# A change to a kernel

A Trainium2 kernel in Tile. Each change is traced through the code before it is run; then its result is given, and at the end why.

## The inputs

From the reference program:

~~~python
D_MODEL = 1024
BATCH = 1
SEQ = 256
DEPTH = 2
GRID_W = 64
CTX_LEN = 256
EPS = 1e-6
N_MOD = 9
D_FF = 2816
CONV_A_W = 256
CONV_A_K = 3
SGU_W = 256
SGU_GROUPS = 4
SGU_GROUP_W = SGU_W // SGU_GROUPS
CHUNK = 128
DA_HEADS = 4
DA_HEAD_DIM = 64
DA_W = DA_HEADS * 2 * DA_HEAD_DIM
ROPE_BASE = 10000.0
ROPE_NF = DA_HEAD_DIM // 4
Q_BLOCK = 128
CONF_W = 256
CONF_K = 31
N_BRANCH = 4
A_OFF = 0
B_OFF = A_OFF + 3 * CONV_A_W
Q_OFF = B_OFF + 2 * SGU_W
K_OFF = Q_OFF + DA_W
V_OFF = K_OFF + DA_W
D_OFF = V_OFF + DA_W
G_OFF = D_OFF + 2 * CONF_W
IN_COLS = G_OFF + N_BRANCH * D_MODEL
kernel_name = "hybrid_gated_mixers_dit_block"
_drawn_inputs = setup_inputs
def setup_inputs(seed: int = 0) -> dict:
    key = jax.random.key(seed)
    ks = iter(jax.random.split(key, 32))
    def nrm(shape, scale):
        return scale * jax.random.normal(next(ks), shape, jnp.float32)
    L, D = DEPTH, D_MODEL
    return {
        "x": nrm((BATCH, SEQ, D), 1.0),
        "c": nrm((BATCH, D), 1.0),
        "ctx": nrm((BATCH, CTX_LEN, D), 1.0),
        "c_ctx": nrm((D,), 1.0),
        "w_ada": nrm((L, D, N_MOD * D), 0.5 * D ** -0.5),
        "b_ada": nrm((L, N_MOD * D), 0.02),
        "norm_g": 1.0 + nrm((L, 3, D), 0.02),
        "ffn1_w1": nrm((L, D, D_FF), D ** -0.5),
        "ffn1_w3": nrm((L, D, D_FF), D ** -0.5),
        "ffn1_w2": nrm((L, D_FF, D), D_FF ** -0.5),
        "ffn2_w1": nrm((L, D, D_FF), D ** -0.5),
        "ffn2_w3": nrm((L, D, D_FF), D ** -0.5),
        "ffn2_w2": nrm((L, D_FF, D), D_FF ** -0.5),
        "w_in": nrm((L, D, IN_COLS), D ** -0.5),
        "conv_a_w": nrm((L, CONV_A_K, CONV_A_W), CONV_A_K ** -0.5),
        "w_a_out": nrm((L, CONV_A_W, D), CONV_A_W ** -0.5),
        "sgu_w": nrm((L, SGU_GROUPS, CHUNK, CHUNK), CHUNK ** -0.5),
        "sgu_b": nrm((L, SGU_GROUPS, CHUNK), 0.02),
        "w_b_out": nrm((L, SGU_W, D), SGU_W ** -0.5),
        "lam_p": nrm((L, 4, DA_HEAD_DIM), 0.1),
        "subln_g": 1.0 + nrm((L, 2 * DA_HEAD_DIM), 0.02),
        "w_c_out": nrm((L, DA_W, D), DA_W ** -0.5),
        "conf_dw": nrm((L, CONF_K, CONF_W), CONF_K ** -0.5),
        "conf_db": nrm((L, CONF_W), 0.02),
        "conf_ln_g": 1.0 + nrm((L, CONF_W), 0.02),
        "conf_ln_b": nrm((L, CONF_W), 0.02),
        "w_d_out": nrm((L, CONF_W, D), CONF_W ** -0.5),
        "w_o": nrm((L, D, D), D ** -0.5),
        "final_g": 1.0 + nrm((D,), 0.02),
    }
def setup_inputs(seed=0):
    import zlib
    import numpy as np
    out = dict(_drawn_inputs(seed))
    spreads = {}
    factors = {'norm_g': 4.042,
     'sgu_b': 41.232,
     'lam_p': 8.0,
     'subln_g': 64.0,
     'conf_db': 55.934,
     'conf_ln_g': 64.0,
     'conf_ln_b': 64.0,
     'final_g': 7.633}
    for name, (base, spread) in spreads.items():
        noise = np.random.default_rng([zlib.crc32(name.encode()), seed]).standard_normal(out[name].shape)
        drawn = base * np.exp(spread * noise) if base else spread * noise
        out[name] = jnp.asarray(drawn.astype(out[name].dtype))
    for name, factor in factors.items():
        out[name] = (out[name] * factor).astype(out[name].dtype)
    return out
~~~

## The kernel

This version passes the check below. Parts that the changes do not touch are left out, as marked.

~~~python
import itertools
from contextlib import ExitStack
import numpy as np
import concourse.bass as bass
import concourse.tile as tile
from concourse import mybir
from concourse._compat import with_exitstack
from concourse.masks import make_identity
F32 = mybir.dt.float32
F32R = mybir.dt.float32r
BF16 = mybir.dt.bfloat16
I32 = mybir.dt.int32
AF = mybir.ActivationFunctionType
ALU = mybir.AluOpType
PSUM = bass.MemoryType.PSUM
P = 128
D = 1024
KD = D // P
SEQ = 256
T = 2 * SEQ
DEPTH = 2
D_FF = 2816
KF = D_FF // P
CW = 256
CONF_K = 31
PAD = CONF_K // 2
HEADS = 4
EPS = 1e-6
AHEAD, NRAW, NW, NA = 30, 3, 3, 36
CONV = {1: 10, 2: 12}
RS = -8192.0
ADA_LATE = 100
DLAG = 2
ADA_FROM = 3
KEEP_LATE = 200
SUBS = ((0, 8), (8, 16), (16, 22))
GC = float(np.sqrt(2.0 / np.pi))
LAM_INIT = [0.8 - 0.6 * float(np.exp(-0.3 * l)) for l in range(DEPTH)]
X_ = slice(0, SEQ)
C_ = slice(SEQ, T)
ALL = slice(0, T)
def f32(ap):
    return ap.bitcast(F32)
@with_exitstack
def backbone(ctx: ExitStack, tc: tile.TileContext, a: dict, out: bass.AP):
    nc = tc.nc
    LO = nc.vector
    V, S, G, PE = nc.vector, nc.scalar, nc.gpsimd, nc.tensor
    cst = ctx.enter_context(tc.tile_pool(name="cst", bufs=1))
    act = ctx.enter_context(tc.tile_pool(name="act", bufs=1))
    wts = ctx.enter_context(tc.tile_pool(name="wts", bufs=1))
    tmp = ctx.enter_context(tc.tile_pool(name="tmp", bufs=1))
    sml = ctx.enter_context(tc.tile_pool(name="sml", bufs=1))
    psm = ctx.enter_context(tc.tile_pool(name="psm", bufs=3, space=PSUM))
    psx = ctx.enter_context(tc.tile_pool(name="psx", bufs=4, space=PSUM))
    pst = ctx.enter_context(tc.tile_pool(name="pst", bufs=1, space=PSUM))
    n_ = [0]
    def nm(s):
        n_[0] += 1
        return f"{s}_{n_[0]}"
    def T2(dt=F32, tag="t2", bufs=6):
        return tmp.tile([P, T] if dt is not BF16 else [P, 2, T], dt, tag=tag, bufs=bufs, name=nm(tag))
    def A2(dt=F32R):
        return act.tile([P, T], dt, tag="a2", bufs=NA, name=nm("a2"))
    def small(shape, dt=F32, tag="s", bufs=4):
        return sml.tile(shape, dt, tag=tag, bufs=bufs, name=nm(tag))
    def pmm():
        return psm.tile([P, T], F32, tag="mm", name=nm("mm"))
    def pax():
        return psx.tile([P, T], F32, tag="ax", name=nm("ax"))
    def pstat():
        return pst.tile([P, T], F32, tag="st", name=nm("st"))
    ident = cst.tile([P, P], F32, name="ident")
    make_identity(nc, ident)
    ones = cst.tile([P, 1], F32, name="ones")
    G.memset(ones, 1.0)
    cs = cst.tile([P, KD, 2], F32, name="cs")
    nc.sync.dma_start(cs, a["cs"])
    X = [act.tile([P, T], F32, tag="X", bufs=KD, name=f"X{k}") for k in range(KD)]
    for k in range(KD):
        nc.sync.dma_start(X[k], a["xT"][k])
    def cload(name, shape):
        t = cst.tile(shape, F32, name=f"c_{name}")
        G.dma_start(t, a[name])
        return t
    b_ada = cload("b_ada", [P, DEPTH, 72, 2])
    norm_g = cload("norm_g", [P, DEPTH, 3, KD, 2])
    final_g = cload("final_g", [P, KD])
    final_s = cst.tile([P, KD], F32, name="final_s")
    rope = cload("rope", [P, 2, SEQ])
    conv_a = cload("conv_a", [P, DEPTH, 2, 3])
    conf_dw = cload("conf_dw", [P, DEPTH, 2, CONF_K])
    conf_v = cload("conf_v", [P, DEPTH, 3, 2])
    subln = cload("subln", [P, DEPTH])
    s32 = cst.tile([P, KD, 32], F32, name="s32")
    G.memset(s32, 0.0)
    th = small([P, KD, 2], tag="sc")
    S.activation(th, cs, AF.Tanh, scale=0.5)
    V.tensor_scalar(th, th, 0.5, 0.5, ALU.mult, ALU.add)
    V.tensor_tensor(s32[:, :, 0:2], th, cs, ALU.mult)
    s_b = cst.tile([P, 2, D], F32, name="s_b")
    def silu_b():
        nc.sync.dma_start(s_b, a["cs_b"])
        for s in range(2):
            for o in range(0, D, T):
                th = T2()
                S.activation(th, s_b[:, s, o:o + T], AF.Tanh, scale=0.5)
                V.tensor_scalar(th, th, 0.5, 0.5, ALU.mult, ALU.add)
                V.tensor_tensor(s_b[:, s, o:o + T], th, s_b[:, s, o:o + T], ALU.mult)
    nlam = cst.tile([P, DEPTH], F32, name="nlam")
    sg = cst.tile([P, DEPTH], F32, name="sg")
    def constants():
        lam_p = T2().rearrange("p (l i d) -> p l i d", l=DEPTH, i=4)
        G.dma_start(lam_p, a["lam_p"])
        lt = T2()[:, :DEPTH * 128].rearrange("p (l i d) -> p l i d", l=DEPTH, i=2)
        V.tensor_tensor(lt, lam_p[:, :, 0::2, :], lam_p[:, :, 1::2, :], ALU.mult)
        ls = small([P, DEPTH, 2], tag="ls", bufs=1)
        V.tensor_reduce(ls, lt, mybir.AxisListType.X, ALU.add)
        S.activation(ls, ls, AF.Exp)
        V.tensor_tensor(nlam, ls[:, :, 1], ls[:, :, 0], ALU.subtract)
        for l in range(DEPTH):
            V.tensor_scalar(nlam[:, l:l + 1], nlam[:, l:l + 1], -LAM_INIT[l], None, ALU.add)
            V.tensor_scalar(sg[:, l:l + 1], subln[:, l:l + 1], 1 - LAM_INIT[l], None, ALU.mult)
        V.tensor_scalar(final_s, final_g, 1.0 / RS, None, ALU.mult)
    mods = [cst.tile([P, 72, 2], F32, name=f"mod{l}") for l in range(DEPTH)]
    nrm_a = [[cst.tile([P, KD, 2], F32, name=f"na{l}{i}") for i in range(3)] for l in range(DEPTH)]
    nrm_b = lambda l, i: mods[l][:, 3 * i * KD:(3 * i + 1) * KD, :]
    gate = [[cst.tile([P, KD, 2], F32, name=f"gt{l}{i}") for i in range(3)] for l in range(DEPTH)]
    def raw_load(src, n):
        r = wts.tile([P, 2048], F32, tag="raw", bufs=NRAW, name=nm("raw"))
        with tc.high_priority(offset=AHEAD):
            nc.sync.dma_start(r[:, :n], src)
        return r
    class Weights(list):
        wide = 1024
    def split_to(hi, lo, r, o, n, prio=AHEAD):
        with tc.high_priority(offset=prio):
            S.copy(hi[:, :n], r[:, o:o + n])
            V.tensor_tensor(lo[:, :n], r[:, o:o + n], f32(hi[:, :n]), ALU.subtract)
        return hi, lo
    def split(r, o, n):
        hi = wts.tile([P, 1024], F32R, tag="whi", bufs=NW, name=nm("whi"))
        lo = wts.tile([P, 1024], F32R, tag="wlo", bufs=NW, name=nm("wlo"))
        return Weights([split_to(hi, lo, r, o, n)])
    kept = {}
    def keep(key, src, n=2048):
        r = raw_load(src, n)
        for o in range(0, n, 1024):
            w = Weights(split_to(A2(), A2(), r, x, T, -KEEP_LATE) for x in range(o, o + 1024, T))
            w.wide = T
            kept.setdefault(key, []).append(w)
    def pair(key, src):
        if key in kept:
            return kept[key]
        r = raw_load(src, 2048)
        return [split(r, 0, 1024), split(r, 1024, 1024)]
    def mm3(ps, lhs, rhs, start, stop):
        (lh, ll), (rh, rl) = lhs, rhs
        PE.matmul(ps, lh, rh, start=start, stop=False)
        PE.matmul(ps, lh, rl, start=False, stop=False)
        PE.matmul(ps, ll, rh, start=False, stop=stop)
    def wk(w, k, n=P):
        i, o = divmod(k * n, w.wide)
        return tuple(x[:, o:o + n] for x in w[i])
    def cols(t, c):
        return t[0][:, c], t[1][:, c]
    def mods_ready(l, j, k):
        i, what = divmod(j, 3)
        v = mods[l][:, j * KD + k.start:j * KD + k.stop, :]
        if what == 1:
            V.scalar_tensor_tensor(nrm_a[l][i][:, k, :], v, 1.0, norm_g[:, l, i, k, :], ALU.add, ALU.mult)
            V.tensor_scalar(nrm_a[l][i][:, k, :], nrm_a[l][i][:, k, :], 1.0 / RS, None, ALU.mult)
        elif what == 2:
            V.tensor_scalar(gate[l][i][:, k, :], v, 1.0 if i == 1 else 0.25, None, ALU.mult)
    def ada_steps(l, js):
        for j in js:
            for k in range(KD):
                m = j * KD + k
                if k % 2 == 0:
                    r = raw_load(a["w_ada"][l, m // 2], 2048)
                with tc.high_priority(offset=-ADA_LATE):
                    for s in range(2):
                        junk = T2(BF16)
                        V.tensor_tensor_reduce(out=junk.rearrange("p a b -> p (a b)"),
                                               in0=r[:, k % 2 * 1024:(k % 2 + 1) * 1024], in1=s_b[:, s, :], scale=1.0,
                                               scalar=0.0, op0=ALU.mult, op1=ALU.add,
                                               accum_out=mods[l][:, m, s:s + 1])
                yield
            v = mods[l][:, j * KD:(j + 1) * KD, :]
            V.tensor_tensor(v, v, b_ada[:, l, j * KD:(j + 1) * KD, :], ALU.add)
            mods_ready(l, j, slice(0, KD))
    def ada_first(k):
        r = raw_load(a["w_ada0"][k], 2048)
        ps = pax()
        for kk in range(KD):
            j = kk % 4
            PE.matmul(ps[32 * j:32 * j + 32, :256], s32[:, kk, :], r[:, kk * 256:(kk + 1) * 256],
                      start=kk < 4, stop=kk >= 4)
        sb = T2()
        S.copy(sb[:, :256], ps[:, :256])
        pt = pax()
        for b in range(2):
            PE.transpose(pt[:, b * P:(b + 1) * P], sb[:, b * P:(b + 1) * P], ident)
        m = small([P, 2, 2], tag="m0")
        V.tensor_reduce(m, pt[:, :256].rearrange("p (b j x) -> p b x j", b=2, j=4)[:, :, 0:2, :],
                        mybir.AxisListType.X, ALU.add)
        o = mods[0][:, 0:16, :].rearrange("p (j k) s -> p j k s", j=2)[:, :, k, :]
        V.tensor_tensor(o, m, b_ada[:, 0, 0:16, :].rearrange("p (j k) s -> p j k s", j=2)[:, :, k, :], ALU.add)
        mods_ready(0, 1, slice(k, k + 1))
    def rsqrt(v, n):
        i = small([P, n], I32, tag=f"ri{n}")
        y = small([P, n], I32, tag=f"ry{n}")
        V.tensor_scalar(i, v.bitcast(I32), 1, None, ALU.logical_shift_right)
        V.tensor_scalar(y, i, -1.0, 1597463007.0, ALU.mult, ALU.add)
        y = y.bitcast(F32)
        for s in (3.0, 12.0, 768.0):
            t = small([P, n], tag=f"rt{n}")
            y2 = small([P, n], tag=f"rv{n}")
            if n <= 2:
                for x in range(n):
                    c = slice(x, x + 1)
                    V.scalar_tensor_tensor(t[:, c], y[:, c], v[:, c], y[:, c], ALU.mult, ALU.mult)
                for x in range(n):
                    c = slice(x, x + 1)
                    V.scalar_tensor_tensor(y2[:, c], t[:, c], s, y[:, c], ALU.subtract, ALU.mult)
            else:
                V.tensor_tensor(t, y, y, ALU.mult)
                V.tensor_tensor(t, t, v, ALU.mult)
                V.scalar_tensor_tensor(y2, t, s, y, ALU.subtract, ALU.mult)
            y = y2
        return y
    def bcast(ps, col):
        PE.matmul(ps, col.to_broadcast([P, P]), ident, start=True, stop=True)
    sq_acc = {}
    def square_in(m, c):
        key = c.start
        if key not in sq_acc:
            sq_acc[key] = tmp.tile([P, SEQ], F32, tag="ssq", bufs=2, name=nm("ssq"))
            S.activation(sq_acc[key], X[m][:, c], AF.Square)
            return
        sq = T2()
        S.activation(sq[:, :SEQ], X[m][:, c], AF.Square)
        V.tensor_tensor(sq_acc[key], sq[:, :SEQ], sq_acc[key], ALU.add)
    rms_out = []
    def rms(c, acc=None):
        if acc is None:
            acc = sq_acc.pop(c.start)
        nt = (c.stop - c.start) // P
        ps = pstat()
        for t in range(nt):
            PE.matmul(ps[:, t:t + 1], acc[:, t * P:(t + 1) * P], ones, start=True, stop=True)
        v = small([P, nt], tag="ms")
        V.tensor_scalar(v, ps[:, :nt], 1.0 / D, EPS, ALU.mult, ALU.add)
        y = rsqrt(v, nt)
        yield
        pb = pax()
        for t in range(nt):
            bcast(pb[:, t * P:(t + 1) * P], y[:, t:t + 1])
        rms_out.append(pb[:, :nt * P])
    def modulate(l, i, c, h, rb, k):
        s = c.start // SEQ
        t = T2()
# ... lines 263 to 266 left out
    def modulated(l, i, c, h):
        yield from rms(c)
        rb = rms_out.pop()
        for k in range(KD):
            modulate(l, i, c, h, rb, k)
    def h_tiles():
        return [tuple(act.tile([P, T], F32R, tag=f"h{x}", bufs=KD, name=nm("h" + x)) for x in "hl")
                for k in range(KD)]
    def residual(m, ps, l, i, c):
        for s in range(c.start // SEQ, c.stop // SEQ):
            xs = slice(s * SEQ, (s + 1) * SEQ)
            V.scalar_tensor_tensor(X[m][:, xs], ps[:, s * SEQ - c.start:(s + 1) * SEQ - c.start],
                                   gate[l][i][:, m, s:s + 1], X[m][:, xs], ALU.mult, ALU.add)
    def halves(c):
        return [slice(o, o + SEQ) for o in range(c.start, c.stop, SEQ)]
    pend = []
    def later(g):
        pend.append(g)
        return g
    def tick():
        for g in list(pend):
            try:
                next(g)
            except StopIteration:
                pend.remove(g)
    def settle(g):
        while g in pend:
            try:
                next(g)
            except StopIteration:
                pend.remove(g)
    def order(ms, c, front=0, back=0):
        if c.stop - c.start == SEQ:
            return [(m, c, True) for m in ms]
        x, y = halves(c)
        f, b = ms[:front], ms[len(ms) - back:]
        def apart(one):
            return [(m, x, True) for m in one] + [(m, y, m != one[-1]) for m in one[::-1]]
        return apart(f) + [(m, c, True) for m in ms[front:len(ms) - back]] + apart(b)
    class Norms:
        def __init__(self, l, i):
            self.l, self.i, self.h, self.g = l, i, None, {}
            self.left = {0: KD, SEQ: KD}
        def add(self, m, c):
            for hh in halves(c):
                square_in(m, hh)
                self.left[hh.start] -= 1
                if not self.left[hh.start]:
                    self.g[hh.start] = later(self.make(hh))
        def make(self, hh):
            self.h = self.h or h_tiles()
            return modulated(self.l, self.i, hh, self.h)
        def need(self, c):
            for hh in halves(c):
                if hh.start in self.g:
                    settle(self.g[hh.start])
            return self.h
    class Final(Norms):
        def __init__(self):
            self.h, self.g, self.left = None, {}, {0: KD}
        def make(self, c):
            yield from rms(c)
            rb = rms_out.pop()
            for k in range(KD):
                t = T2()
                V.scalar_tensor_tensor(t[:, c], X[k][:, c], final_s[:, k:k + 1], rb, ALU.mult, ALU.mult)
                nc.sync.dma_start(out[k], t[:, c])
    def swiglu(ps, g, cc):
        m = cc.stop - cc.start
        t = T2()
        S.activation(t[:, :m], ps[0][:, :m], AF.Tanh, scale=0.5)
        u = T2()
        V.scalar_tensor_tensor(u[:, :m], t[:, :m], 1.0, ps[0][:, :m], ALU.add, ALU.mult)
        V.tensor_tensor(u[:, :m], u[:, :m], ps[1][:, :m], ALU.mult)
        S.copy(g[0][:, cc], u[:, :m])
        V.tensor_tensor(g[1][:, cc], u[:, :m], f32(g[0][:, cc]), ALU.subtract)
    def ffn(l, f, src, c, nxt, ada=(), first=None, ahead=()):
        i = 2 * f
        ada = iter(ada)
        for lo_j, hi_j in SUBS:
            g = {}
            js = list(range(lo_j, hi_j))
            if lo_j == 0 and first is not None:
                g = first()
                js = js[len(g):]
            g.update({j: (A2(), A2()) for j in js})
            for j, cc, fresh in order(js, c, front=2 if lo_j == 0 and first is None else 0):
                h = src.need(cc)
                if fresh:
                    w = pair(("ffn", j), a["ffn_a"][l, f, j])
                m = cc.stop - cc.start
                ps = []
                for y in range(2):
                    q = pmm()
                    for k in range(KD):
                        mm3(q[:, :m], wk(w[y], k), cols(h[k], cc), k == 0, k == KD - 1)
                    ps.append(q)
                    if first is not None or j >= ADA_FROM or lo_j:
                        next(ada, None)
                swiglu(ps, g[j], cc)
                if kept and cc.stop == c.stop and j == (0 if c == ALL else 1):
                    kept.clear()
                tick()
                if hi_j == KF and j >= hi_j - len(ahead):
                    ahead[j - hi_j]()
            nk = hi_j - lo_j
            last = hi_j == KF
            for n, (m, cc, fresh) in enumerate(order(list(range(KD)), c, back=4 if last else 0)):
                if fresh:
                    r = raw_load(a["ffn_b"][l, f, m][:, lo_j * P:hi_j * P], nk * P)
                    w = split(r, 0, nk * P)
                q = pmm()
                for k in range(nk):
                    mm3(q[:, :cc.stop - cc.start], wk(w, k), cols(g[lo_j + k], cc), k == 0, k == nk - 1)
                residual(m, q, l, i, cc)
                if last:
                    nxt.add(m, cc)
                else:
                    next(ada, None)
                tick()
        for _ in ada:
            pass
    def to_hl(src, n=T):
        hi, lo = A2(), A2()
        S.copy(hi[:, :n], src)
        V.tensor_tensor(lo[:, :n], src, f32(hi[:, :n]), ALU.subtract)
        return hi, lo
    def mix(l, nrm, c, nxt, ahead=()):
        n = c.stop - c.start
        ns = n // SEQ
        nt = n // P
        halves_c = halves(c)
        h = nrm.need(X_)
        W = SEQ + 2 * PAD
        def v3(x):
            return x[:, :n].rearrange("p (s t) -> p s t", t=SEQ)
        def feat(w, cc=c):
            nrm.need(cc)
            q = pmm()
            m = cc.stop - cc.start
            for k in range(KD):
                mm3(q[:, :m], wk(w, k), cols(h[k], cc), k == 0, k == KD - 1)
            return q
        def half(src, i):
            r = raw_load(src[:, 1024 * i:1024 * (i + 1)], 1024)
            return split(r, 0, 1024)
        cos, sin = rope[:, 0, :], rope[:, 1, :]
        swap = list(range(16, 32)) + list(range(16))
        def rotary(f, ps):
            S.copy(f, ps)
            rot = T2()
            V.stream_shuffle(rot[:, X_], f, swap)
            V.tensor_tensor(rot[:, X_], rot[:, X_], sin, ALU.mult)
            V.tensor_tensor(f, f, cos, ALU.mult)
            V.tensor_tensor(f, rot[:, X_], f, ALU.add)
        class Head:
            def __init__(self, hd):
                self.hd = hd
                self.q = [(A2(), A2()) for _ in range(2)]
                for m in range(2):
                    for x in self.q[m]:
                        G.memset(f32(x)[64 * (1 - m):64 * (2 - m), :n], 0.0)
                self.k = (A2(), A2())
                self.of = A2(F32)
            def put_q(self, ps, cc):
                w = cc.stop - cc.start
                src = ps
                if cc.start == 0:
                    f = T2()
                    rotary(f[:, X_], ps[:, X_])
                    self.split_q(f[:, X_], X_)
                    if cc.stop == T:
                        self.split_q(ps[:, C_], C_)
                else:
                    self.split_q(ps[:, :w], cc)
            def split_q(self, f, cc):
                for m in range(2):
                    rows = slice(64 * m, 64 * m + 64)
                    hi, lo = self.q[m]
                    S.copy(hi[rows, cc], f[rows])
                    V.tensor_tensor(lo[rows, cc], f[rows], f32(hi[rows, cc]), ALU.subtract)
            def put_k(self, ps, cc):
                hi, lo = self.k
                parts = []
                if cc.start == 0:
                    f = T2()
                    rotary(f[:, X_], ps[:, X_])
                    parts.append((f[:, X_], X_))
                if cc.stop == T:
                    parts.append((ps[:, C_.start - cc.start:C_.stop - cc.start], C_))
                for p, x in parts:
                    S.copy(hi[:, x], p)
                    V.tensor_tensor(lo[:, x], p, f32(hi[:, x]), ALU.subtract)
# ... lines 460 to 469 left out
        def values(cc):
            nrm.need(cc)
            ts = range(cc.start // P, cc.stop // P)
            pv = {t: pmm() for t in ts}
            for b in range(2):
                for s, w in enumerate(pair(("v", b), a["w_v"][l][:, 2048 * b:2048 * (b + 1)])):
                    for k2 in range(2):
                        k = 4 * b + 2 * s + k2
                        for t in ts:
                            mm3(pv[t], cols(h[k], slice(t * P, (t + 1) * P)), wk(w, k2, 512), k == 0, k == KD - 1)
                tick()
            for t in ts:
                S.copy(vv[t][0], pv[t])
                V.tensor_tensor(vv[t][1], pv[t], f32(vv[t][0]), ALU.subtract)
        def begin():
            heads[0] = H = Head(0)
            w = pair("qk", a["w_qk"][l, 0])
            H.put_q(feat(w[0], X_), X_)
            tick()
            H.put_k(feat(w[1], X_), X_)
            tick()
            values(X_)
            w = pair("qk", a["w_qk"][l, 0])
            H.put_k(feat(w[1], C_), C_)
            tick()
            if ns == 2:
                H.put_q(feat(w[0], C_), C_)
                tick()
            values(C_)
            kept.clear()
        on = [None] * HEADS
        def unit(H, s, qt, at):
            qs, ks = (X_, ALL) if s == 0 else (C_, C_)
            nk = ks.stop - ks.start
            nkt = nk // P
            q0 = qs.start + qt * P
            sums = small([P, 2], tag="sums")
            nb = small([P, 2], tag="nb")
# ... lines 508 to 547 left out
            for t in range(2):
                PE.matmul(ps[:, t:t + 1], sq[:, t * P:(t + 1) * P], ones, start=True, stop=True)
            v = small([P, 2], tag="ms")
            V.tensor_scalar(v, ps[:, :2], 1.0 / P, EPS, ALU.mult, ALU.add)
            y = rsqrt(v, 2)
            yield
            pb = pstat()
            for t in range(2):
                bcast(pb[:, t * P:(t + 1) * P], y[:, t:t + 1])
            V.scalar_tensor_tensor(H.of[:, qs], pb[:, :SEQ], 1.0 / RS, H.of[:, qs], ALU.mult, ALU.mult)
            if s == 0:
                on[H.hd] = (A2(), A2())
            hi, lo = on[H.hd]
            S.copy(hi[:, qs], H.of[:, qs])
            V.tensor_tensor(lo[:, qs], H.of[:, qs], f32(hi[:, qs]), ALU.subtract)
        def gelu2(dst, ps, m):
            s1 = T2()
            S.activation(s1[:, :m], ps, AF.Square)
            V.tensor_scalar(s1[:, :m], s1[:, :m], 0.044715 * GC, GC, ALU.mult, ALU.add)
            V.tensor_tensor(s1[:, :m], s1[:, :m], ps, ALU.mult)
            S.activation(s1[:, :m], s1[:, :m], AF.Tanh)
            V.scalar_tensor_tensor(dst, s1[:, :m], 1.0, ps, ALU.add, ALU.mult)
        def ln_stats(z, mv, t2):
            for t in range(2):
                st = small([P, 6], tag="bn")
                V.bn_stats(st, z[:, t * 256:(t + 1) * 256])
                V.bn_aggr(mv[:, 2 * t2 + t, :], st)
        def ln_apply(zs, mv, eps):
            vr = small([P, nt], tag="ms")
            V.tensor_scalar(vr, mv[:, :, 1], eps, None, ALU.add)
            rs = rsqrt(vr, nt)
            V.tensor_scalar(rs, rs, 1.0 / RS, None, ALU.mult)
            for t in range(nt):
                zz = zs[t // 2][:, (t % 2) * 256:(t % 2 + 1) * 256]
                V.tensor_scalar(zz, zz, mv[:, t, 0:1], rs[:, t:t + 1], ALU.subtract, ALU.mult)
        vn, u2, yb = [], [], []
        ws_ = []
        def v_fill():
            r = raw_load(a["sgu_wT"][l], 512)
            ws_.append(Weights([split_to(A2(), A2(), r, 0, 512)]))
            w = pair(None, a["w_bv"][l])
            mv = small([P, nt, 2], tag="mv", bufs=2)
# ... lines 590 to 631 left out
        dwh = small([P, 2, CONF_K], tag="dwh", bufs=1)
        V.tensor_scalar(dwh, conf_dw[:, l], 0.5, None, ALU.mult)
        gb = small([P, 2, 2], tag="gb", bufs=1)
        V.tensor_scalar(gb, conf_v[:, l, 1:3, :], 0.5, None, ALU.mult)
        accs, yd = [], []
        def padded():
            pd = tmp.tile([P, 2, W], F32, tag="pad", bufs=2, name=nm("pad"))
            G.memset(pd, 0.0)
            return pd
# ... lines 641 to 653 left out
        taps, done = [], []
        def taps_of(pd, acc, ct):
            for j in range(CONF_K):
                src = pd[:, :ns, j:j + SEQ]
# ... lines 658 to 662 left out
        def convolve(m):
            for _ in range(m):
                while taps and next(taps[0], taps) is taps:
                    taps.pop(0)
# ... lines 667 to 719 left out
        for hd in range(HEADS):
            H = heads[hd]
# ... lines 722 to 730 left out
        for _ in others:
            tick()
        later(spatial())
        for _ in d_fill():
            tick()
        def gate_of(w):
            q = feat(w)
            t = A2(F32)
            S.activation(t[:, :n], q[:, :n], AF.Tanh, scale=0.5)
            tick()
            return t
        def gated(w, kk, ys, t, tot):
            q = pmm()
            for k, y in enumerate(ys):
                mm3(q[:, :n], wk(w, kk + k), cols(y, slice(0, n)), k == 0, k == len(ys) - 1)
            V.scalar_tensor_tensor(t[:, :n], t[:, :n], 1.0, q[:, :n], ALU.add, ALU.mult)
            if tot is not None:
                V.tensor_tensor(t[:, :n], t[:, :n], tot[:, :n], ALU.add)
            return t
        tots = []
        for m in range(KD):
            w = pair(None, a["w_g"][l, m][:, 0:2048])
            ts = [gate_of(w[0]), gate_of(w[1])]
            convolve(CONV[ns])
            ts.append(gate_of(half(a["w_g"][l, m], 2)))
            if m == 0:
                while len(pend):
# ... lines 758 to 771 left out
        for m in range(KD + DLAG):
# ... lines 773 to 779 left out
            if m % 4 == 0:
                w = split(raw_load(a["w_do"][l, m // 4], 1024), 0, 1024)
            tot = gated(w, 2 * (m % 4), yd, ts[m], tots[m])
            hi, lo = A2(), A2()
            S.activation(hi[:, :n], tot[:, :n], AF.Copy, scale=0.5)
            V.scalar_tensor_tensor(lo[:, :n], tot[:, :n], 0.5, f32(hi[:, :n]), ALU.mult, ALU.subtract)
            merged.append((hi, lo))
            if m % 4 == 3 and ahead:
                ahead.pop(0)()
        for m, cc, fresh in order(list(range(KD)), c, back=4):
            if fresh:
                r = raw_load(a["w_o"][l, m], 1024)
                w = split(r, 0, 1024)
            q = pmm()
            for k in range(KD):
                lc = slice(cc.start - c.start, cc.stop - c.start)
                mm3(q[:, :cc.stop - cc.start], wk(w, k), cols(merged[k], lc), k == 0, k == KD - 1)
            residual(m, q, l, 1, cc)
            nxt.add(m, cc)
            tick()
    n0 = Norms(0, 0)
    n0.h = h_tiles()
    def first():
        acc = T2()
        S.activation(acc, X[0], AF.Square)
        for k in range(1, KD):
            sq = T2()
            S.activation(sq, X[k], AF.Square)
            V.tensor_tensor(acc, sq, acc, ALU.add)
        rb = []
        for g in rms(ALL, acc):
            ada_first(0)
        rb = rms_out.pop()
        ps = [pmm() for _ in range(3)] + [pax() for _ in range(2)] + [pstat()]
        for k in range(KD):
            r = raw_load(a["ffn_a0"][k], 768)
            w = split(r, 0, 768)
            for c in (X_, C_):
                modulate(0, 0, c, n0.h, rb[:, c], k)
            if k < KD - 1:
                ada_first(k + 1)
            for j in range(6):
                mm3(ps[j], wk(w, j), n0.h[k], k == 0, k == KD - 1)
        silu_b()
        constants()
        g = {j: (A2(), A2()) for j in range(3)}
        for j in range(3):
            swiglu(ps[2 * j:2 * j + 2], g[j], ALL)
        return g
    def for_ffn(l, f):
        return [lambda j=j: keep(("ffn", j), a["ffn_a"][l, f, j]) for j in range(2)]
    def for_mix(l):
        return [lambda: keep("qk", a["w_qk"][l, 0])] + [
            lambda b=b: keep(("v", b), a["w_v"][l][:, 2048 * b:2048 * (b + 1)]) for b in range(2)]
    n1, n2 = Norms(0, 1), Norms(0, 2)
    ffn(0, 0, n0, ALL, n1, ada_steps(0, range(2, 9)), first, for_mix(0))
    mix(0, n1, ALL, n2, for_ffn(0, 1))
    n3 = Norms(1, 0)
# ... lines 838 to 845 left out
def _layout(i):
    f = lambda x: np.ascontiguousarray(x, dtype=np.float32)
    L = DEPTH
    g = {}
    cat = np.concatenate([i["x"][0], i["ctx"][0]], axis=0)
    g["xT"] = f(cat.T.reshape(KD, P, T))
    g["cs"] = f(np.stack([i["c"][0], i["c_ctx"]], -1).reshape(KD, P, 2).transpose(1, 0, 2))
    def kp(w, n):
        *b, K, M = w.shape
        w = w.reshape(*b, K // P, P, M // n, n)
        nb = len(b)
        w = np.moveaxis(w, (nb + 2, nb + 1), (nb, nb + 1))
        return w.reshape(*b, M // n, P, K // P * n)
    g["cs_b"] = f(np.broadcast_to(np.stack([i["c"][0], i["c_ctx"]]), (P, 2, D)))
    wa = i["w_ada"].reshape(L, KD, P, 9216)
    g["w_ada0"] = f(wa[0, ..., :2048].reshape(KD, P, 2, KD, P).transpose(3, 1, 0, 2, 4).reshape(KD, P, 2048))
    g["w_ada"] = f(i["w_ada"].transpose(0, 2, 1).reshape(L, 36, 2, P, D).transpose(0, 1, 3, 2, 4).reshape(L, 36, P, 2 * D))
    twice = lambda x: np.repeat(x[..., None], 2, axis=-1)
    g["b_ada"] = f(twice(i["b_ada"].reshape(L, 72, P).transpose(2, 0, 1)))
    g["norm_g"] = f(twice(i["norm_g"].reshape(L, 3, KD, P).transpose(3, 0, 1, 2)))
    g["final_g"] = f(i["final_g"].reshape(KD, P).T)
    g["ffn_a"] = f(np.stack([np.concatenate([kp(i[f"ffn{k}_w1"], P), kp(i[f"ffn{k}_w3"], P)], -1)
                             for k in (1, 2)], 1))
    g["ffn_a0"] = f(np.stack([i["ffn1_w1"][0, :, :384].reshape(KD, P, 3, P),
                              i["ffn1_w3"][0, :, :384].reshape(KD, P, 3, P)], 3).reshape(KD, P, 768))
    g["ffn_b"] = f(np.stack([kp(i[f"ffn{k}_w2"], P) for k in (1, 2)], 1))
    w = i["w_in"]
    t = kp(w, P)
    two = lambda x, y: np.concatenate([t[:, x], t[:, y]], -1)
    g["w_a"] = f(np.stack([two(2, 4), two(3, 5), two(0, 1)], 1))
    g["w_bu"] = f(two(6, 7))
    g["w_bv"] = f(kp(w[..., 1024:1280], 256)[:, 0])
    g["w_qk"] = f(np.stack([two(10 + j, 14 + j) for j in range(HEADS)], 1))
    g["w_v"] = f(kp(w[..., 2304:2816], 512)[:, 0])
    g["w_d"] = f(np.stack([two(22, 24), two(23, 25)], 1))
    g["w_g"] = f(np.concatenate([t[:, 26 + 8 * b:34 + 8 * b] for b in range(4)], -1))
    g["w_out"] = f(np.concatenate([kp(i[n], P) for n in ("w_a_out", "w_b_out", "w_c_out")], -1))
    d = kp(i["w_d_out"], P)
    g["w_do"] = f(np.concatenate([d[:, x::4] for x in range(4)], -1))
    g["w_o"] = f(kp(i["w_o"], P))
    g["sgu_wT"] = f(i["sgu_w"].transpose(0, 3, 1, 2).reshape(L, P, 512))
    g["sgu_b"] = f(np.repeat(i["sgu_b"].reshape(L, 2, 2, 1, P), 64, axis=3).reshape(L, 2, P, P).transpose(0, 2, 1, 3))
    g["conv_a"] = f(i["conv_a_w"].reshape(L, 3, 2, P).transpose(3, 0, 2, 1))
    g["conf_dw"] = f(i["conf_dw"].reshape(L, CONF_K, 2, P).transpose(3, 0, 2, 1))
    g["conf_v"] = f(np.stack([i["conf_db"], i["conf_ln_g"], i["conf_ln_b"]], 1).reshape(L, 3, 2, P).transpose(3, 0, 1, 2))
    g["subln"] = f(i["subln_g"].T)
    g["lam_p"] = f(np.broadcast_to(i["lam_p"], (P, L, 4, 64)))
    tok = np.arange(SEQ)
    inv = (10000.0 ** (-np.arange(16, dtype=np.float32) / np.float32(16))).astype(np.float32)
    d = np.arange(P) % 64
    pos = np.where((d // 32 == 0)[:, None], (tok // 64)[None], (tok % 64)[None]).astype(np.float32)
    ang = (pos * inv[d % 16][:, None]).astype(np.float32)
    sign = np.where((d % 32) // 16 == 0, -1.0, 1.0).astype(np.float32)[:, None]
    g["rope"] = f(np.stack([np.cos(ang), np.sin(ang) * sign], 1))
    return g
def kernel(**inputs):
    import concourse.bacc as bacc
    from concourse.bass_utils import run_bass_kernel_spmd
    nc = bacc.Bacc("TRN2", target_bir_lowering=False, num_devices=1)
    arrays = _layout({k: np.asarray(v) for k, v in inputs.items()})
    aps = {k: nc.dram_tensor(f"in_{k}", v.shape, F32, kind="ExternalInput").ap() for k, v in arrays.items()}
    out = nc.dram_tensor("out_xT", (KD, P, SEQ), F32, kind="ExternalOutput").ap()
    with tile.TileContext(nc) as tc:
        backbone(tc, aps, out)
    r = run_bass_kernel_spmd(nc, [{f"in_{k}": v for k, v in arrays.items()}], core_ids=[0])
    o = r.results[0]["out_xT"].reshape(D, SEQ)
    return np.ascontiguousarray(o.T).reshape(1, SEQ, D)
~~~

## The check

Each version is built for the chip and then run in the instruction-level simulator with its race detector on. The run must end, and the outputs must be finite and agree with the reference within bounds. A version can fail by a data race, a semaphore race, a deadlock, NaN or inf, wrong values, a read of memory that it has not written, or a refusal by the build. The simulator fills memory that was never written with NaN and refuses most reads of bytes that still belong to an earlier tile. Tile gives a tile its slot at its first write; tiles of one tag take their slots in the order in which the code first writes them, while other ready work may be reordered; a deadlock over slots is found when the kernel is built.

## Change 1, to the kernel above

~~~diff
--- before.py
+++ after.py
@@ -26,11 +26,13 @@
 PAD = CONF_K // 2
 HEADS = 4
 EPS = 1e-6
-AHEAD, NRAW, NW, NA = 30, 3, 3, 36
+AHEAD, NRAW, NW, NA = 30, 5, 3, 36
 CONV = {1: 10, 2: 12}
 RS = -8192.0
 ADA_LATE = 100
 DLAG = 2
+BACK, BACK_O, FRONT = 4, 4, 2
+NMM, NT2 = 4, 6
 ADA_FROM = 3
 KEEP_LATE = 200
 SUBS = ((0, 8), (8, 16), (16, 22))
@@ -45,20 +47,21 @@
 def backbone(ctx: ExitStack, tc: tile.TileContext, a: dict, out: bass.AP):
     nc = tc.nc
     LO = nc.vector
+    ADD = nc.vector
     V, S, G, PE = nc.vector, nc.scalar, nc.gpsimd, nc.tensor
     cst = ctx.enter_context(tc.tile_pool(name="cst", bufs=1))
     act = ctx.enter_context(tc.tile_pool(name="act", bufs=1))
     wts = ctx.enter_context(tc.tile_pool(name="wts", bufs=1))
     tmp = ctx.enter_context(tc.tile_pool(name="tmp", bufs=1))
     sml = ctx.enter_context(tc.tile_pool(name="sml", bufs=1))
-    psm = ctx.enter_context(tc.tile_pool(name="psm", bufs=3, space=PSUM))
-    psx = ctx.enter_context(tc.tile_pool(name="psx", bufs=4, space=PSUM))
+    psm = ctx.enter_context(tc.tile_pool(name="psm", bufs=NMM, space=PSUM))
+    psx = ctx.enter_context(tc.tile_pool(name="psx", bufs=7 - NMM, space=PSUM))
     pst = ctx.enter_context(tc.tile_pool(name="pst", bufs=1, space=PSUM))
     n_ = [0]
     def nm(s):
         n_[0] += 1
         return f"{s}_{n_[0]}"
-    def T2(dt=F32, tag="t2", bufs=6):
+    def T2(dt=F32, tag="t2", bufs=NT2):
         return tmp.tile([P, T] if dt is not BF16 else [P, 2, T], dt, tag=tag, bufs=bufs, name=nm(tag))
     def A2(dt=F32R):
         return act.tile([P, T], dt, tag="a2", bufs=NA, name=nm("a2"))
@@ -70,6 +73,8 @@
         return psx.tile([P, T], F32, tag="ax", name=nm("ax"))
     def pstat():
         return pst.tile([P, T], F32, tag="st", name=nm("st"))
+    s32 = cst.tile([P, KD, 32], F32, name="s32")
+    G.memset(s32, 0.0)
     ident = cst.tile([P, P], F32, name="ident")
     make_identity(nc, ident)
     ones = cst.tile([P, 1], F32, name="ones")
@@ -92,8 +97,6 @@
     conf_dw = cload("conf_dw", [P, DEPTH, 2, CONF_K])
     conf_v = cload("conf_v", [P, DEPTH, 3, 2])
     subln = cload("subln", [P, DEPTH])
-    s32 = cst.tile([P, KD, 32], F32, name="s32")
-    G.memset(s32, 0.0)
     th = small([P, KD, 2], tag="sc")
     S.activation(th, cs, AF.Tanh, scale=0.5)
     V.tensor_scalar(th, th, 0.5, 0.5, ALU.mult, ALU.add)
@@ -127,7 +130,7 @@
     nrm_b = lambda l, i: mods[l][:, 3 * i * KD:(3 * i + 1) * KD, :]
     gate = [[cst.tile([P, KD, 2], F32, name=f"gt{l}{i}") for i in range(3)] for l in range(DEPTH)]
     def raw_load(src, n):
-        r = wts.tile([P, 2048], F32, tag="raw", bufs=NRAW, name=nm("raw"))
+        r = wts.tile([P, 1024], F32, tag="raw", bufs=NRAW, name=nm("raw"))
         with tc.high_priority(offset=AHEAD):
             nc.sync.dma_start(r[:, :n], src)
         return r
@@ -136,7 +139,9 @@
     def split_to(hi, lo, r, o, n, prio=AHEAD):
         with tc.high_priority(offset=prio):
             S.copy(hi[:, :n], r[:, o:o + n])
-            V.tensor_tensor(lo[:, :n], r[:, o:o + n], f32(hi[:, :n]), ALU.subtract)
+            for q in range(0, n, T):
+                e = min(n, q + T)
+                V.tensor_tensor(lo[:, q:e], r[:, o + q:o + e], f32(hi[:, q:e]), ALU.subtract)
         return hi, lo
     def split(r, o, n):
         hi = wts.tile([P, 1024], F32R, tag="whi", bufs=NW, name=nm("whi"))
@@ -144,16 +149,15 @@
         return Weights([split_to(hi, lo, r, o, n)])
     kept = {}
     def keep(key, src, n=2048):
-        r = raw_load(src, n)
         for o in range(0, n, 1024):
-            w = Weights(split_to(A2(), A2(), r, x, T, -KEEP_LATE) for x in range(o, o + 1024, T))
+            r = raw_load(src[:, o:o + 1024], 1024)
+            w = Weights(split_to(A2(), A2(), r, x, T, -KEEP_LATE) for x in range(0, 1024, T))
             w.wide = T
             kept.setdefault(key, []).append(w)
     def pair(key, src):
         if key in kept:
             return kept[key]
-        r = raw_load(src, 2048)
-        return [split(r, 0, 1024), split(r, 1024, 1024)]
+        return [split(raw_load(src[:, o:o + 1024], 1024), 0, 1024) for o in (0, 1024)]
     def mm3(ps, lhs, rhs, start, stop):
         (lh, ll), (rh, rl) = lhs, rhs
         PE.matmul(ps, lh, rh, start=start, stop=False)
@@ -176,13 +180,12 @@
         for j in js:
             for k in range(KD):
                 m = j * KD + k
-                if k % 2 == 0:
-                    r = raw_load(a["w_ada"][l, m // 2], 2048)
+                r = raw_load(a["w_ada"][l, m // 2][:, m % 2 * D:(m % 2 + 1) * D], D)
                 with tc.high_priority(offset=-ADA_LATE):
                     for s in range(2):
                         junk = T2(BF16)
                         V.tensor_tensor_reduce(out=junk.rearrange("p a b -> p (a b)"),
-                                               in0=r[:, k % 2 * 1024:(k % 2 + 1) * 1024], in1=s_b[:, s, :], scale=1.0,
+                                               in0=r, in1=s_b[:, s, :], scale=1.0,
                                                scalar=0.0, op0=ALU.mult, op1=ALU.add,
                                                accum_out=mods[l][:, m, s:s + 1])
                 yield
@@ -190,11 +193,13 @@
             V.tensor_tensor(v, v, b_ada[:, l, j * KD:(j + 1) * KD, :], ALU.add)
             mods_ready(l, j, slice(0, KD))
     def ada_first(k):
-        r = raw_load(a["w_ada0"][k], 2048)
+        r = [A2(F32) for _ in range(4)]
+        for x in range(4):
+            nc.sync.dma_start(r[x], a["w_ada0"][k][:, x * T:(x + 1) * T])
         ps = pax()
         for kk in range(KD):
             j = kk % 4
-            PE.matmul(ps[32 * j:32 * j + 32, :256], s32[:, kk, :], r[:, kk * 256:(kk + 1) * 256],
+            PE.matmul(ps[32 * j:32 * j + 32, :256], s32[:, kk, :], r[kk // 2][:, kk % 2 * 256:(kk % 2 + 1) * 256],
                       start=kk < 4, stop=kk >= 4)
         sb = T2()
         S.copy(sb[:, :256], ps[:, :256])
@@ -277,6 +282,13 @@
             xs = slice(s * SEQ, (s + 1) * SEQ)
             V.scalar_tensor_tensor(X[m][:, xs], ps[:, s * SEQ - c.start:(s + 1) * SEQ - c.start],
                                    gate[l][i][:, m, s:s + 1], X[m][:, xs], ALU.mult, ALU.add)
+    def together(ws, h, cc):
+        m = cc.stop - cc.start
+        qs = [pmm() for _ in ws]
+        for k in range(KD):
+            for q, w in zip(qs, ws):
+                mm3(q[:, :m], wk(w, k), cols(h[k], cc), k == 0, k == KD - 1)
+        return qs
     def halves(c):
         return [slice(o, o + SEQ) for o in range(c.start, c.stop, SEQ)]
     pend = []
@@ -324,13 +336,17 @@
     class Final(Norms):
         def __init__(self):
             self.h, self.g, self.left = None, {}, {0: KD}
+            self.xg = [A2(F32).rearrange("p (k t) -> p k t", k=2) for _ in range(KD // 2)]
         def make(self, c):
             yield from rms(c)
             rb = rms_out.pop()
-            for k in range(KD):
-                t = T2()
-                V.scalar_tensor_tensor(t[:, c], X[k][:, c], final_s[:, k:k + 1], rb, ALU.mult, ALU.mult)
-                nc.sync.dma_start(out[k], t[:, c])
+            for o in range(0, KD, 2):
+                t = T2().rearrange("p (k t) -> p k t", k=2)
+                V.tensor_tensor(t, self.xg[o // 2], rb.unsqueeze(1).to_broadcast([P, 2, SEQ]), ALU.mult)
+                (nc.sync if o % 4 else S).dma_start(out[:, o:o + 2, :], t)
+        def add(self, m, c):
+            S.mul(self.xg[m // 2][:, m % 2, :], X[m][:, c], final_s[:, m:m + 1])
+            super().add(m, c)
     def swiglu(ps, g, cc):
         m = cc.stop - cc.start
         t = T2()
@@ -350,19 +366,19 @@
                 g = first()
                 js = js[len(g):]
             g.update({j: (A2(), A2()) for j in js})
-            for j, cc, fresh in order(js, c, front=2 if lo_j == 0 and first is None else 0):
+            for j, cc, fresh in order(js, c, front=FRONT if lo_j == 0 and first is None else 0):
                 h = src.need(cc)
                 if fresh:
                     w = pair(("ffn", j), a["ffn_a"][l, f, j])
                 m = cc.stop - cc.start
-                ps = []
-                for y in range(2):
-                    q = pmm()
-                    for k in range(KD):
-                        mm3(q[:, :m], wk(w[y], k), cols(h[k], cc), k == 0, k == KD - 1)
-                    ps.append(q)
-                    if first is not None or j >= ADA_FROM or lo_j:
-                        next(ada, None)
+                if lo_j == 0 and j < 2:
+                    ps = together(w, h, cc)
+                else:
+                    ps = []
+                    for y in range(2):
+                        ps += together(w[y:y + 1], h, cc)
+                        if first is not None or j >= ADA_FROM or lo_j:
+                            next(ada, None)
                 swiglu(ps, g[j], cc)
                 if kept and cc.stop == c.stop and j == (0 if c == ALL else 1):
                     kept.clear()
@@ -371,7 +387,7 @@
                     ahead[j - hi_j]()
             nk = hi_j - lo_j
             last = hi_j == KF
-            for n, (m, cc, fresh) in enumerate(order(list(range(KD)), c, back=4 if last else 0)):
+            for n, (m, cc, fresh) in enumerate(order(list(range(KD)), c, back=BACK if last else 0)):
                 if fresh:
                     r = raw_load(a["ffn_b"][l, f, m][:, lo_j * P:hi_j * P], nk * P)
                     w = split(r, 0, nk * P)
@@ -401,12 +417,7 @@
         def v3(x):
             return x[:, :n].rearrange("p (s t) -> p s t", t=SEQ)
         def feat(w, cc=c):
-            nrm.need(cc)
-            q = pmm()
-            m = cc.stop - cc.start
-            for k in range(KD):
-                mm3(q[:, :m], wk(w, k), cols(h[k], cc), k == 0, k == KD - 1)
-            return q
+            return together([w], nrm.need(cc), cc)[0]
         def half(src, i):
             r = raw_load(src[:, 1024 * i:1024 * (i + 1)], 1024)
             return split(r, 0, 1024)
@@ -484,17 +495,17 @@
         def begin():
             heads[0] = H = Head(0)
             w = pair("qk", a["w_qk"][l, 0])
-            H.put_q(feat(w[0], X_), X_)
-            tick()
-            H.put_k(feat(w[1], X_), X_)
+            q, k = together(w, nrm.need(X_), X_)
+            H.put_q(q, X_)
+            H.put_k(k, X_)
             tick()
             values(X_)
             w = pair("qk", a["w_qk"][l, 0])
-            H.put_k(feat(w[1], C_), C_)
+            qk = together(w[-ns:], nrm.need(C_), C_)
+            H.put_k(qk.pop(), C_)
+            if qk:
+                H.put_q(qk.pop(), C_)
             tick()
-            if ns == 2:
-                H.put_q(feat(w[0], C_), C_)
-                tick()
             values(C_)
             kept.clear()
         on = [None] * HEADS
@@ -745,7 +756,7 @@
                 mm3(q[:, :n], wk(w, kk + k), cols(y, slice(0, n)), k == 0, k == len(ys) - 1)
             V.scalar_tensor_tensor(t[:, :n], t[:, :n], 1.0, q[:, :n], ALU.add, ALU.mult)
             if tot is not None:
-                V.tensor_tensor(t[:, :n], t[:, :n], tot[:, :n], ALU.add)
+                ADD.tensor_tensor(t[:, :n], t[:, :n], tot[:, :n], ALU.add)
             return t
         tots = []
         for m in range(KD):
@@ -786,7 +797,7 @@
             merged.append((hi, lo))
             if m % 4 == 3 and ahead:
                 ahead.pop(0)()
-        for m, cc, fresh in order(list(range(KD)), c, back=4):
+        for m, cc, fresh in order(list(range(KD)), c, back=BACK_O):
             if fresh:
                 r = raw_load(a["w_o"][l, m], 1024)
                 w = split(r, 0, 1024)
@@ -800,10 +811,10 @@
     n0 = Norms(0, 0)
     n0.h = h_tiles()
     def first():
-        acc = T2()
+        acc = A2(F32)
         S.activation(acc, X[0], AF.Square)
         for k in range(1, KD):
-            sq = T2()
+            sq = A2(F32)
             S.activation(sq, X[k], AF.Square)
             V.tensor_tensor(acc, sq, acc, ALU.add)
         rb = []
@@ -820,11 +831,11 @@
                 ada_first(k + 1)
             for j in range(6):
                 mm3(ps[j], wk(w, j), n0.h[k], k == 0, k == KD - 1)
-        silu_b()
-        constants()
         g = {j: (A2(), A2()) for j in range(3)}
         for j in range(3):
             swiglu(ps[2 * j:2 * j + 2], g[j], ALL)
+        silu_b()
+        constants()
         return g
     def for_ffn(l, f):
         return [lambda j=j: keep(("ffn", j), a["ffn_a"][l, f, j]) for j in range(2)]
@@ -904,9 +915,9 @@
     nc = bacc.Bacc("TRN2", target_bir_lowering=False, num_devices=1)
     arrays = _layout({k: np.asarray(v) for k, v in inputs.items()})
     aps = {k: nc.dram_tensor(f"in_{k}", v.shape, F32, kind="ExternalInput").ap() for k, v in arrays.items()}
-    out = nc.dram_tensor("out_xT", (KD, P, SEQ), F32, kind="ExternalOutput").ap()
+    out = nc.dram_tensor("out_xT", (P, KD, SEQ), F32, kind="ExternalOutput").ap()
     with tile.TileContext(nc) as tc:
         backbone(tc, aps, out)
     r = run_bass_kernel_spmd(nc, [{f"in_{k}": v for k, v in arrays.items()}], core_ids=[0])
-    o = r.results[0]["out_xT"].reshape(D, SEQ)
-    return np.ascontiguousarray(o.T).reshape(1, SEQ, D)
+    o = r.results[0]["out_xT"].reshape(P, KD, SEQ)
+    return np.ascontiguousarray(o.transpose(2, 1, 0)).reshape(1, SEQ, D)
~~~

### Trace

1. Hunks in order.
- Constants: `NRAW` 3 to 5; new `BACK`, `BACK_O`, `FRONT`, `NMM = 4`, `NT2 = 6`.
- Pools: tag `mm` gets 4 banks instead of 3; tag `ax` gets `7 - NMM` = 3 instead of 4; `st` keeps 1. `ADD` is new; `s32` moves up.
- `raw` tiles shrink from [P, 2048] to [P, 1024]; `split_to` subtracts in 512-column pieces.
- `keep`, `pair` and `ada_steps` load 1024 columns at a time.
- `ada_first` loads `w_ada0[k]` into four `a2` tiles instead of one `raw` tile.
- `together` is new; `ffn`, `feat` and `begin` use it.
- `Final` gains `xg` (four `a2` tiles), written by `S.mul` in `add`; the output becomes (P, KD, SEQ).
- `first()` takes `acc` and `sq` from `a2`; `silu_b()` and `constants()` move behind the `swiglu` calls.
- `_layout` is untouched; `kernel` transposes the output differently.

2. Bank count: 4 + 3 + 1 = 8 banks of 2 KiB, and each [P, 512] F32 tile fills one. The total fits. The question is then whether three `ax` slots cover the most that are live together, since that tag lost one.

3. The heaviest printed user of `ax` is `first()`. Between the hunk at new line 811 and the one at 831 both offsets are +11, so this line is unchanged: `ps = [pmm() for _ in range(3)] + [pax() for _ in range(2)] + [pstat()]`. Thus `ps[3]` and `ps[4]` are `ax` tiles. Two more printed sources of the tag run beside them: `pb = pax()` in `rms`, kept as `rb`, and the `ps` and `pt` of each `ada_first`.

4. First writes of tag `ax`, in code order:
- `ada_first(0)` runs at the `yield` of `rms(ALL, acc)`: its `ps` (A0), then its `pt` (B0).
- `rms` resumes and `bcast` writes `pb` (R).
- Trip k = 0: two `modulate` calls, then `ada_first(1)`: A1, B1. Only afterwards comes `mm3(ps[j], ...)` for j = 0..5, which first writes `ps[3]` (C3) and `ps[4]` (C4).
- Trip k = 1: `modulate`, then `ada_first(2)`: A2', B2'.

So the order is A0, B0, R, A1, B1, C3, C4, A2', B2', and so on up to `ada_first(7)`.

5. Assigning three slots. A0, B0 and R take slots 0, 1 and 2. A0 is freed once `S.copy(sb[:, :256], ps[:, :256])` has read it, and B0 after its `tensor_reduce`, so A1 and B1 get slots 0 and 1. They end likewise. C3 and C4 then take slots 0 and 1. Slot 2 still holds R.

6. A2' now needs a slot. Which of R, C3 and C4 can be released before A2' is written?
- C3 and C4 accumulate over `k == 0` to `k == KD - 1` and are read by `swiglu(ps[2 * j:2 * j + 2], g[j], ALL)` after the loop. Their last matmul reads `n0.h[7]`, which `modulate(0, 0, c, n0.h, rb[:, c], 7)` produces.
- R is handed to `modulate` in every trip, k = 0..7, as `rb[:, c]`. Its release depends on its last accessor, in trip 7.

7. Does trip 7 need A2'? The scale and shift of feature block k come out of `ada_first(k)`: it writes `mods[0][:, 0:16, :]` at index k, and `mods_ready(0, 1, slice(k, k + 1))` writes `nrm_a[0][0][:, k, :]`. Part of `modulate`'s body is left out, so its exact operands cannot be quoted. Its arguments are `l, i, c, h, rb, k`, and the code puts `ada_first(k + 1)` ahead of the `modulate` of trip k + 1, with `norm_g` folded only into `nrm_a`. Block 7's values come from `ada_first(7)`, whose `ax` tiles stand behind A2' in the tag's order. Block 2 already needs `ada_first(2)` itself.

The cycle is therefore: A2' waits for a slot; the slots are held by R, C3 and C4; C3 and C4 end only after `h[2]` to `h[7]`; `h[2]` waits for `nrm_a` of block 2; that value comes from A2'. R's last read, in trip 7, stands behind the same chain.

8. Could a different schedule avoid it? C3's first write cannot move behind A2', since tiles of one tag are first written in code order. R cannot be dropped either. Even if A2' and B2' took turns in one slot, that slot would have to be a fourth. The old pool had `bufs=4`: R, C3 and C4 held three, and A and B alternated in the last. That is exactly the count the passing kernel lived on. The fourth `mm` bank does not help, because `first()` uses only three `pmm` tiles and `ada_first` asks for `pax`.

9. Do the other edits in `first()` ease this? `acc` and `sq` move to `a2`, which is SBUF. The weight block of `ada_first` moves to `a2` as well: nine tiles for squares plus four per `ada_first` pass through 36 slots and are freed as read. Neither touches `ax`. Moving `silu_b()` and `constants()` comes after the loop; `s_b` and `nlam` are still written before their users, since `ada_steps` advances and `mix` runs only after `first()` returns. No relief.

10. `raw` at [P, 1024]: the printed loads are 1024 (`pair`, `keep`, `half`, `w_do`, `w_o`, `ada_steps` with `D`), 768 (`ffn_a0`), 512 (`sgu_wT`) and at most `nk * P` = 1024 (`ffn_b`). All fit. Space falls from 24 KiB to 20 KiB per partition. In `ada_steps`, `in0=r` is [P, 1024] against `s_b[:, s, :]` of 1024. Left-out fills may load too; nothing is concluded about them.

11. `together` in `begin`: with `ns == 2`, `w[-2:]` yields q then k; `pop()` gives k to `put_k`, then q to `put_q`. With `ns == 1` only k is computed. Correct. Two `whi`/`lo` pairs are live against `NW = 3`, and two `mm` tiles against 4.

12. `Final`: `S.mul` writes both halves of each `xg` tile before `make` reads it, since `make` starts when `left` reaches zero. `rb` broadcast is the only PSUM input of that `tensor_tensor`. `out[:, o:o + 2, :]` matches (P, KD, SEQ), and `transpose(2, 1, 0)` gives SEQ, KD, P, so feature k·128 + p. Sound.

13. Weighing: the places in steps 10 to 12 close. The shrunken `ax` pool in steps 4 to 8 leaves `ada_first(2)` without a bank on every schedule, and this lies near the start of the kernel. The forecast is a slot deadlock over tag `ax`, to be reported while the kernel is built, before any value is computed.

Verdict before the run: it deadlocks (chance of passing: 4 in 100).

### Result

The version deadlocked.

~~~text
DeadlockException: Deadlock detected!
Tile sgub_3064_15391 (needed by I-15392, InstDMACopy from kernel.py::626) is waiting for a slot of tag 'sgub' of pool 'sml' (bufs=1); all of that tag's slots are held by sgub_1191_5494.
Tile pad_1199_5547 (needed by I-5548, InstMemset from kernel.py::650) is waiting for a slot of tag 'pad' of pool 'tmp' (bufs=2); all of that tag's slots are held by pad_1082_5053, pad_1154_5330.
Tile dwh_2777_13985 (needed by I-13986, InstTensorScalarPtr from kernel.py::644) is waiting for a slot of tag 'dwh' of pool 'sml' (bufs=1); all of that tag's slots are held by dwh_770_3578.
Tile gb_2778_13987 (needed by I-13988, InstTensorScalarPtr from kernel.py::646) is waiting for a slot of tag 'gb' of pool 'sml' (bufs=1); all of that tag's slots are held by gb_771_3580.
Tile ax_73_330 (needed by I-331, InstMatmult from kernel.py::202) is waiting for a slot of tag 'ax' of pool 'psx' (bufs=3); all of that tag's slots are held by ax_44_236, ax_48_244, ax_49_245.
Tile whi_117_549 (needed by I-551, InstTensorCopy from kernel.py::141) is waiting for a slot of tag 'whi' of pool 'wts' (bufs=3); all of that tag's slots are held by whi_104_489, whi_78_369, whi_91_429.
Tile raw_183_806 (needed by I-807, InstDMACopy from kernel.py::135) is waiting for a slot of tag 'raw' of pool 'wts' (bufs=5); all of that tag's slots are held by raw_116_547, raw_129_607, raw_142_667, raw_176_767, raw_179_774.
If the tiles on a line above must be live at the same time, raise bufs= for their tag or give some of them another tag.
  line 919, in kernel: with tile.TileContext(nc) as tc:
~~~

## Trying a fix

Steps 4 to 8 found it: `ax_73` is the `ps` of `ada_first(2)`, waiting at line 202; `ax_44` is `rb`, and `ax_48` and `ax_49` are `ps[3]` and `ps[4]`. One accumulator can move to the fourth `mm` bank, which `first()` leaves idle.

~~~diff
--- before.py
+++ after.py
@@ -822,5 +822,5 @@
             ada_first(0)
         rb = rms_out.pop()
-        ps = [pmm() for _ in range(3)] + [pax() for _ in range(2)] + [pstat()]
+        ps = [pmm() for _ in range(4)] + [pax()] + [pstat()]
         for k in range(KD):
             r = raw_load(a["ffn_a0"][k], 768)
~~~

In `first()`, `ax` now holds `rb` and `ps[4]`, leaving its third slot for the two tiles of each `ada_first` in turn, as the fourth did before. Four accumulators fill `mm`, and nothing else there asks for that tag before `swiglu` reads them. PSUM stays at 8 banks. The remaining risk is a left-out part of `mix` that needs four live `ax` tiles, which this deadlock could hide; the other waits listed look like its consequences. Chance of passing: 90 in 100.

The patched version passed the check.

The pass confirms that one accumulator in the fourth `mm` bank ends the build's deadlock, and that `mix`, left-out lines included, builds and computes correctly with three `ax` slots. It is a cure, in the simulator; the patched version was not run on a chip. It gives up only the `mm` bank that was spare in `first()`. The split 4, 1, 1 is written out, so changing `NMM` either way would need that line recounted.

## Why change 1 failed

The deciding rule is the one about slots: a tile whose tag has no free slot waits until a tile of that tag has had its last use, and tiles of one tag are first written in code order. If those last uses themselves need the waiting tile, no order exists. Four `ax` slots protected these lines before: three held across the loop and one for the `ada_first` pair in turn.

On a chip. The build stops while the instructions are being ordered, so no program exists and nothing reaches a chip.

The trace in hindsight. Steps 4 to 8 decided it: they reached the real cause, with the same waiter and the same three holders that the message names.

One false count, in step 9: "nine tiles for squares". `acc` plus `sq` for k = 1 to 7 is eight; the verdict does not depend on it. Step 11 also miscounts for the printed call `mix(0, n1, ...)`: `for_mix(0)` has kept the `qk` weights by then, so `pair` returns `a2` tiles there and not "Two `whi`/`lo` pairs"; this does not touch the verdict either.

Step 7 rested on the left-out body of `modulate` and argued from its arguments and the call order. The result supports that reading.

The later steps on `together` and `Final` were not tested by the failing run, because the build ended first. The patched version keeps those edits and passes, which tests them together but none of them alone.

To carry over. When a tag loses slots, as where PSUM banks move to another tag, count for it the tiles that stay live across a whole loop plus the most that one trip must hold at once beside them. Here `rb` and two accumulators already fill three `ax` slots, so `ada_first` finds none free; a fourth slot cures it, and so does moving one accumulator to the tag that gained the bank.
